# A change to a kernel

A Trainium2 kernel in raw Bass. Each change is traced through the code before it is run; then its result is given, and at the end why.

## The inputs

From the reference program:

~~~python
D_MODEL = 1024
BATCH = 1
SEQ = 512
DEPTH = 2
N_MEM = 256
EPS = 1e-6
HEAD_DIM = 128
RET_HEADS = D_MODEL // (2 * HEAD_DIM)
RET_DK = HEAD_DIM
RET_DV = HEAD_DIM
RET_CHUNK = 128
ROPE_BASE = 10000.0
HG_HEADS = D_MODEL // (2 * HEAD_DIM)
HG_DK = HEAD_DIM
HG_DV = HEAD_DIM
HG_CHUNK = 64
F_FLOOR = 1e-6
DSA_HEADS = D_MODEL // HEAD_DIM
DSA_HD = HEAD_DIM
DSA_BRANCHES = ((128, 1), (512, 4), (2048, 16))
DSA_BLOCK = 128
REL_BUCKETS = 32
REL_MAX_DIST = 2048
XA_HEADS = 4
XA_HD = D_MODEL // XA_HEADS
D_FF = ((8 * D_MODEL // 3 + 127) // 128) * 128
CONV_W = 3
N_EVEN = (DEPTH + 1) // 2
N_ODD = DEPTH // 2
EV_SIZES = (RET_HEADS * RET_DK, RET_HEADS * RET_DK, RET_HEADS * RET_DV, RET_HEADS * RET_DV,
            HG_HEADS * HG_DK, HG_HEADS * HG_DK, HG_HEADS * HG_DV, HG_HEADS * HG_DV)
EV_IN = sum(EV_SIZES)
EV_OUT = RET_HEADS * RET_DV + HG_HEADS * HG_DV
OD_IN = 3 * DSA_HEADS * DSA_HD
OD_OUT = DSA_HEADS * DSA_HD
HEAD_DIM_2 = 64
D_ATTN = D_MODEL // 2
def setup_inputs(seed=0):
    out = dict(first_inputs(seed))
    for name, value in second_inputs(seed + 1).items():
        if name != "x":
            out[name + "_2"] = value
    return out
def setup_inputs(seed=0):
    import zlib
    import numpy as np
    out = dict(_drawn_inputs(seed))
    spreads = {}
    factors = {'ev_ret_norm_g': 3.48,
     'ev_hg_norm_g': 3.3,
     'od_q_norm_g': 8.0,
     'od_k_norm_g': 8.0,
     'xa_norm_g': 8.0,
     'xa_mem_norm_g': 6.813,
     'xa_q_norm_g': 8.0,
     'xa_k_norm_g': 8.0,
     'ffn_conv_b': 4.454,
     'q_norm_g_2': 21.444,
     'k_norm_g_2': 8.0,
     'norm_ffn_g_2': 3.242,
     'pool_scale_2': 3.101}
    for name, (base, spread) in spreads.items():
        noise = np.random.default_rng([zlib.crc32(name.encode()), seed]).standard_normal(out[name].shape)
        drawn = base * np.exp(spread * noise) if base else spread * noise
        out[name] = jnp.asarray(drawn.astype(out[name].dtype))
    for name, factor in factors.items():
        out[name] = (out[name] * factor).astype(out[name].dtype)
    return out
~~~

## The kernel

This version passes the check below. Parts that the changes do not touch are left out, as marked.

~~~python
import contextlib
import math
import numpy as np
import concourse.bass as bass
from concourse import mybir
F32 = mybir.dt.float32
F32R = mybir.dt.float32r
I32 = mybir.dt.int32
ALU = mybir.AluOpType
ACT = mybir.ActivationFunctionType
AX = mybir.AxisListType
P = 128
# ... lines 13 to 15 left out
KT = D // P
ST = S // P
FT = 22
# ... lines 19 to 23 left out
for _name, _n in (("mix", KT), ("xa", KT), ("mem", KT), ("xq", 2), ("xk", 2), ("ffn", KT),
                  ("cw", 3 * FT), ("cb", FT)):
# ... lines 26 to 32 left out
for _name, _n in (("mix", KT), ("q", 1), ("k", 1), ("cw", 6), ("ps", KT), ("ffn", KT)):
    P2[_name] = (sum(n for _, n in P2.values()), _n)
P2_N = sum(n for _, n in P2.values())
UNITS_1 = (70, 66)
# ... lines 37 to 50 stand in the diff
def freed(idx):
    held = [n for n in range(idx) if SLOTS[n] == SLOTS[idx]]
    return held[-1] + 1 if held else max(n for n in range(NP) if SLOTS[n] == SLOTS[idx]) + 1 - NP
FILL_V1, FILL_V2, FILL_V3, FILL_O = (0, 1), (2, 3, 5, 7), (9, 11, 13, 15), (18, 22, 26, 30, 34, 36)
# ... lines 55 to 67 left out
def tables():
# ... lines 69 to 86 left out
    pool = np.stack([np.repeat(1.0 / np.minimum(t[None, :] + 1, windows[i][:, None]), half, 0)
# ... lines 88 to 104 left out
class Pos:
    def __init__(self):
        self.base, self.off = 0, 0
    @property
    def v(self):
        return self.base + self.off
# ... lines 111 to 116 left out
class Counts:
    def __init__(self, eng, chain_sem=None):
        self.eng, self.sem = eng, chain_sem
        self.job = Pos()
        self.unit = Pos()
        self.piece = Pos()
        self.ar = Pos()
        self.sq = Pos()
        self.stat = Pos()
        self.bc = Pos()
        self.nrm = Pos()
        self.rw = Pos()
        self.sm = Pos()
        self.row = Pos()
        self.lay = Pos()
        self.hd = Pos()
        self.mg = Pos()
        self.mh = Pos()
# ... lines 135 to 141 stand in the diff
                    "row": self.row, "lay": self.lay,
                    "hd": self.hd, "mg": self.mg, "mh": self.mh, "pv": self.pv, "chain": self.chain,
                    "p7": self.p7, "s7": self.s7, "e7": self.e7, "k7": self.k7, "xt": self.xt}
    def link(self, ins):
# ... lines 146 to 149 left out
    def repeat(self, n, **per):
        before = {k: (pos.base, pos.off) for k, pos in self.all.items()}
        with self.eng.Fori(0, n) as i:
            for k, pos in self.all.items():
                if per.get(k, 0):
                    pos.base = pos.base + i * per[k]
            yield i
        for k, (base, off) in before.items():
            pos = self.all[k]
            grew = pos.off - off
            assert grew in (0, per.get(k, 0)), (k, grew, per.get(k, 0))
            pos.base, pos.off = base, off + n * grew
    def layers(self, n, **per):
        before = {k: (pos.base, pos.off) for k, pos in self.all.items()}
        for i in range(n):
            for k, pos in self.all.items():
                pos.base, pos.off = before[k][0] + i * per.get(k, 0), before[k][1]
            yield i
            for k, (base, off) in before.items():
                grew = self.all[k].off - off
                assert i == n - 1 or grew in (0, per.get(k, 0)), (k, grew, per.get(k, 0))
def program(nc, a, out, scratch):
    ctx = contextlib.ExitStack()
    with ctx:
        WS_T = 44
        base = (nc.sbuf_base + 31) // 32 * 32
        ws = ctx.enter_context(nc.sbuf_tensor("ws", [P, WS_T, S], F32))
        assert nc.sbuf_base - base == WS_T * S * 4
        wsr = nc.alloc_sbuf_tensor_at("wsr", [P, WS_T, S], F32R, offset=base)
# ... lines 179 to 188 left out
        wL = sb("wL", [P, 2, UNIT], F32R)
        assert nc.sbuf_base - wl_at == 2 * UNIT * 4
        wl_raw = nc.alloc_sbuf_tensor_at("wl_raw", [P, 2, UNIT], F32, offset=wl_at)
        sq = sb("sq", [P, 2, 2, S])
# ... lines 193 to 199 left out
        rbt = hmask[:, 0:4, :].rearrange("p a b -> p (a b)")
# ... lines 201 to 222 left out
        G = ctx.enter_context(nc.psum_tensor("G", [P, 4, S], F32))
        psS = ctx.enter_context(nc.psum_tensor("psS", [P, 2, S], F32))
# ... lines 225 to 236 left out
        rb_pair = rbt.unsqueeze(1).to_broadcast([P, 2, S])
# ... lines 238 to 244 left out
        at = 0
        for half in (8, 16, 32, 64, 128):
            n = S // half
            sums[half] = ws[:, SD + 2, at:at + 4 * n].rearrange("p (h n) -> p h n", h=4)
            at += 4 * n
        hsx1 = flat(SX1, 2).rearrange("p (h m c) -> p h m c", h=4, m=2)
        memt = [flat(at, 4).rearrange("p (k c) -> p k c", c=M) for at in MEMT]
        kx = flat(KX, 4).rearrange("p (k c) -> p k c", c=M)
        mH = [wsr[:, at:at + 4, :].rearrange("p a b -> p (a b)").rearrange("p (k c) -> p k c", c=M) for at in MH]
        mL = [wsr[:, at:at + 4, :].rearrange("p a b -> p (a b)").rearrange("p (k c) -> p k c", c=M) for at in ML]
# ... lines 255 to 259 left out
        aH, aL = wsr[:, 0:FT, :], wsr[:, FT:2 * FT, :]
        hidden_raw = ws[:, FT:2 * FT, :]
        def tiles4(t, k):
            return t[:, k:k + 2, :].rearrange("p a (b c) -> p (a b) c", c=256)
        xn = ws[:, 28:36, :]
        xb = {(i, s): xn[:, 4 * i:4 * i + 4, 256 * s:256 * s + 256] for i in range(2) for s in range(2)}
        sums_t = {n: tiles4(ws, 36 + 2 * (n - 1)) for n in (1, 2, 3, 4)}
        X_SRC = {"11": xb[0, 0], "21": xb[1, 0], "22": xb[1, 1], "t1": sums_t[1], "t2": sums_t[2], "t3": sums_t[3],
                 "t4": sums_t[4]}
        X_OF = {1: "11", 2: "21", 3: "22", 4: "t4", 5: "t1", 6: "t2", 7: "t3"}
        XH, XL = {}, {}
        for n, name in enumerate(("11", "21", "t1")):
# ... lines 272 to 274 left out
        def piece(w, idx):
            s_ = SLOTS[idx]
# ... lines 277 to 279 left out
        def operand7(idx):
            p = "gu".index(PRODUCTS[idx][0])
            n = PRODUCTS[idx][1]
            if n == 5:
                return piece(wl_raw, idx)
            return part(p, *{1: (0, 0), 2: (0, 1), 3: (0, 1), 4: (1, 1), 6: (0, 0), 7: (1, 0)}[n])
        REGION = {("g", 1): G[:, 0, 0:256], ("g", 5): G[:, 1, 0:256], ("g", 2): psS[:, 1, 0:256],
                  ("u", 1): G[:, 2, 0:256], ("u", 5): G[:, 3, 0:256], ("u", 2): psT[:, 1, 0:256]}
        INTO = {1: 1, 6: 1, 7: 1, 4: 1, 2: 2, 5: 5, 3: 5}
        left, right = slice(0, 256), slice(256, 512)
# ... lines 290 to 296 left out
        job_done, job_free, piece_done = sem("job_done"), sem("job_free"), sem("piece_done")
# ... lines 298 to 302 left out
        taps_ready, prod_ready = sem("taps_ready"), sem("prod_ready")
# ... lines 304 to 336 left out
        prod7, round7, low7, sum7 = sem("prod7"), sem("round7"), sem("low7"), sem("sum7")
        add7, save7 = sem("add7"), sem("save7")
        xn_ready, xt_ready, xh_ready, xl_ready = sem("xn_ready"), sem("xt_ready"), sem("xh_ready"), sem("xl_ready")
# ... lines 340 to 342 left out
        JOBS_ALL = sum(JOBS_1) + 2 * JOBS_2
# ... lines 344 to 346 left out
        def colx(name, i, n=1):
            o = PX[name][0] + i
            return parx[:, o:o + n]
        def col2(name, i, n=1):
# ... lines 351 to 357 stand in the diff
        def _(sp):
            half = UNIT // 2
            def load_x(m):
                sp.dma_start(x[:, 2 * m:2 * m + 2, :], a["x"][:, 2 * m:2 * m + 2, :]).then_inc(x_in[m], 16)
# ... lines 362 to 369 left out
            for dst, s_ in ((parx[:], a["parx"]), (par2[:], a["par2"]), (fb[:], a["fb"]),
                            (causal[:], a["causal"]), (hmask[:], a["hg_masks"])):
                sp.dma_start(dst, s_).then_inc(par_in, 16)
# ... lines 373 to 375 left out
            for l in range(2):
                first = l * UNITS_2 + sum(UNITS_1)
# ... lines 378 to 388 left out
                with sp.Fori(len(ORDER_2) // 2, UNITS_2 // 2) as i:
# ... lines 390 to 401 left out
        def _(pe):
# ... lines 403 to 407 left out
            def end_job(mm):
                mm.then_inc(job_done, 1)
                c.job.off += 1
            def passes(o, w0, w1, op, k, cols, first, last, swap=False, u=None):
                u = c.unit.p if u is None else u
                for n, (w, h) in enumerate(((wH, op[0]), (wH, op[1]), (wL, op[0]))):
                    wt, mv = w[:, u, w0:w1], h[:, k, cols]
                    mm = pe.matmul(o, mv if swap else wt, wt if swap else mv,
                                   start=first and n == 0, stop=last and n == 2)
                return mm
            def two_tiles(op, kts, ncol=256, a0=0, w=S, first=True, last=True, operand=None):
                for i, k in enumerate(kts):
                    if operand:
                        operand(k)
                    for t in range(2):
                        w0 = i * ncol + (a0 + t) * P
                        mm = passes(G[:, c.job.p * 2 + t, 0:w], w0, w0 + P, op, k, slice(0, w),
                                    first and i == 0, last and i == len(kts) - 1)
# ... lines 426 to 441 left out
            def normed(k):
                pe.wait_ge(nl_ready, c.nrm.v + k + 1)
            def stats(kind, m, ntt=ST, npairs=4, st=st, added=None):
                if m == 0:
                    wait(pe, ms_ready, c.stat.v)
# ... lines 447 to 476 left out
            def total():
                pe.wait_ge(sum_ready, c.sm.v + 1)
                wait(pe, ms_ready, c.stat.v)
# ... lines 480 to 486 left out
            def spread(w=S, o=None, pair=False):
                pe.wait_ge(cols_ready, c.bc.v + 1)
# ... lines 489 to 498 left out
            def last_tiles(op, pieces):
                take_job()
                take_unit()
                two_tiles(op, pieces[0], last=False).then_inc(piece_done, 1)
# ... lines 503 to 511 left out
            def residual(op, pieces=None, mem=False, operand=None, begun=None, final=False):
                for jj in range(4):
# ... lines 514 to 520 left out
                    else:
                        take_job()
                        for n, kts in enumerate(pieces):
                            take_unit()
                            mm = two_tiles(op, kts, first=n == 0, last=n == len(pieces) - 1,
# ... lines 526 to 528 left out
                            else:
                                mm.then_inc(piece_done, 1)
                                c.piece.off += 1
# ... lines 532 to 534 left out
            def first_jobs(spread_out=True, halves_in=False, keys=False):
                def first(k):
                    if halves_in and k == 4:
                        take_unit()
                    pe.wait_ge(rl_ready, c.rw.v + k + 1)
# ... lines 540 to 553 left out
                c.rw.off += 8
# ... lines 555 to 613 left out
            def seven(first=False):
                needs = {2: 0, 4: 1, 8: 2, 9: 3, 12: 4}
                for idx, (of, n) in enumerate(PRODUCTS):
                    if first and idx in (0, 2):
                        pe.wait_ge(job_free, c.job.v + (1 if idx == 0 else 2))
# ... lines 619 to 627 stand in the diff
                        pe.wait_ge(save7, c.k7.v + 6)
                    elif idx in (4, 8, 9, 12):
                        pe.wait_ge(add7, c.e7.v + needs[idx])
                    pe.wait_ge(low7, c.p7.v - NP + behind(idx))
                    o = REGION[of, INTO[n]]
                    high, low = XH[X_OF[n]], XL[X_OF[n]]
                    for k in range(4):
                        for m, (w, h) in enumerate(((wH, high), (wH, low), (wL, high))):
                            mm = pe.matmul(o, piece(w, idx)[:, k, :], h[:, k, :],
                                           start=(n in (1, 2, 5) and k == 0 and m == 0), stop=(k == 3 and m == 2),
                                           skip_group_check=True)
# ... lines 639 to 652 stand in the diff
                def hidden(k):
                    if k == 0:
                        pe.wait_ge(save7, c.k7.v)
                        pe.wait_ge(add7, c.e7.v)
                    if k % 2 == 0:
                        pe.wait_ge(ffn_ready, c.hd.v + (k // 2 + 2))
                residual(a_op, operand=hidden, pieces=(range(0, 8), range(8, 16), range(16, 22)), final=final)
                c.hd.off += FT // 2
            def ffn(final=False):
                first_jobs()
                with c.repeat(FT // 2 - 1, job=2, unit=2):
                    plain(h_op)
                    plain(h_op)
                def hidden(k):
                    if k % 2 == 0:
                        pe.wait_ge(ffn_ready, c.hd.v + (k // 2 + 2))
                residual(a_op, operand=hidden, pieces=(range(0, 8), range(8, 16), range(16, 22)), final=final)
                c.hd.off += FT // 2
# ... lines 671 to 673 left out
            def bias_rows(part):
                if part == 0:
                    pe.wait_ge(b33_in, 32)
                    pe.wait_ge(b33_mask, 1)
                    pe.wait_ge(ms_ready, c.stat.v)
# ... lines 679 to 686 left out
            for l in range(2):
                if l == 0:
# ... lines 689 to 752 left out
                    for lev in range(8):
                        for h in range(4):
# ... lines 755 to 760 left out
                            if n == 0:
                                pe.wait_ge(ms_ready, c.stat.v)
# ... lines 763 to 840 left out
                else:
# ... lines 842 to 906 left out
                    pe.wait_ge(ms_ready, c.stat.v)
# ... lines 908 to 960 left out
                for j in range(4):
                    plain(h_op, operand=normed if j == 0 else None)
                    spread(w=M)
                    if j:
                        pe.wait_ge(ms_ready, c.stat.v)
# ... lines 966 to 995 left out
            for l in c.layers(2, **LAYER):
# ... lines 997 to 1042 left out
                def key_norm():
                    pe.wait_ge(ms_ready, c.stat.v)
# ... lines 1045 to 1077 left out
                pe.wait_ge(ms_ready, c.stat.v)
                before = c.job.v
                for d in range(16 + 2):
# ... lines 1081 to 1102 left out
                    if r >= 0:
# ... lines 1104 to 1106 left out
                        elif r == 16:
                            pe.wait_ge(job_free, values)
                            pe.wait_ge(ms_ready, c.stat.v)
# ... lines 1110 to 1122 left out
                for jj, bank in enumerate((None, psS, psT, None)):
                    if bank is None:
                        take_job()
                    for t in range(2):
                        o = 2 * jj + t
                        dst = G[:, c.job.p * 2 + t, :] if bank is None else bank[:, t, :]
# ... lines 1129 to 1159 left out
        def _(act):
            c = Counts(act, act_chain)
            activation = nc.scalar.activation
            def split(done=job_done, count=None):
                g = c.unit
                act.wait_ge(raw_in[g.p], (g.base + (g.off - g.p)) * 8 + 16)
                if count is not None:
                    act.wait_ge(done, count)
                activation(wH[:, g.p, :], raw[:, g.p, :], ACT.Copy).then_inc(wh_ready, 1)
                g.off += 1
            def step(read=None, unit=True):
                act.wait_ge(job_done, c.job.v + 1)
# ... lines 1172 to 1188 left out
            def store(dst, func):
                def read(g):
                    activation(dst, g, func).then_inc(act_read, 1)
# ... lines 1192 to 1199 left out
            def residual(pieces=False, mem=None, gain=None, begun=False, final=False):
# ... lines 1201 to 1204 left out
                for jj in range(4):
                    if pieces:
                        for n in range(1 if final and jj == 3 else 2):
                            act.wait_ge(piece_done, c.piece.v + 1)
                            c.piece.off += 1
                            split(piece_done, c.piece.v)
                    if final:
                        if jj < 3:
                            c.job.off += 1
                            act.wait_ge(job_done, c.job.v)
                            split(job_done, c.job.v)
# ... lines 1216 to 1218 left out
                    if gain:
                        for k in (2 * jj, 2 * jj + 1):
                            activation(hH[:, k, :], x[:, k, :], ACT.Identity, scale=gain(k)).then_inc(rh_ready, 1)
                            c.rw.off += 1
                    square(x[:, 2 * jj:2 * jj + 2, :])
                    split(job_done, c.job.v)
# ... lines 1225 to 1250 left out
            def copy_rows(pt, at=lambda r: (r // ST, r % ST), n=None):
                def copy(r):
                    h, qt = at(r)
# ... lines 1254 to 1257 left out
            def ffn(l, gain, final=False):
                def pair_step(i):
                    if l is not None:
                        c.job.off += 1
                        split(job_done, c.job.v)
                        act.wait_ge(job_free, c.job.v + 2)
                        for t in range(2):
                            ins = activation(sq[:, 0, t, :], tn[:, t, :], ACT.Identity,
                                             bias=par1[:, l, bass.ds(i * 2 + (P1["cb"][0] + t), 1)],
                                             scale=par1[:, l, bass.ds(i * 2 + (P1["cw"][0] + 2 * FT + t), 1)])
                        ins.then_inc(act_y, 1)
                    else:
# ... lines 1270 to 1272 left out
                        split(job_done, c.job.v)
                    if l is not None:
                        act.wait_ge(taps_ready, c.hd.v + 1)
                        activation(sq[:, 0], sq[:, 0], ACT.Gelu_apprx_tanh).then_inc(act_g, 1)
                    act.wait_ge(prod_ready, c.hd.v + 1)
                    activation(aH[:, bass.ds(i * 2, 2), :], sq[:, 1], ACT.Copy).then_inc(ffn_h, 1)
                    c.job.off += 1
                    c.hd.off += 1
                    split(job_done, c.job.v)
                with c.repeat(FT // 2, job=2, unit=2, hd=1) as i:
                    pair_step(i)
                act.wait_ge(ffn_ready, c.hd.v + 1)
                residual(pieces=True, gain=gain, final=final)
            def ffn7(gain, final=False):
                sums_of = {3: 1, 4: 3, 7: 2, 11: 4, 6: 5, 8: 7, 10: 6, 12: 8}
                def round_(idx, ahead=0):
                    at = ahead
                    if idx in (0, 2):
                        p = idx // 2
                        act.wait_ge(raw_in[p], (c.unit.base + (c.unit.off + 2 * at)) * 8 + 16)
                    if idx in sums_of:
                        act.wait_ge(sum7, c.s7.v + (8 * at + sums_of[idx]))
# ... lines 1295 to 1301 stand in the diff
                    of, n = PRODUCTS[m]
                    act.wait_ge(prod7, c.p7.v + (m + 1))
                    if m == 1:
                        act.wait_ge(add7, c.e7.v)
# ... lines 1306 to 1312 stand in the diff
                    if 2 * i + 1 >= 10:
                        act.wait_ge(prod7, c.p7.v + 7)
                    activation(aH[:, 2 * i:2 * i + 2, :], hidden_raw[:, 2 * i:2 * i + 2, :], ACT.Copy).then_inc(ffn_h, 1)
                def x_high(names):
                    for name in names:
                        if name[0] == "t":
                            act.wait_ge(xt_ready, c.xt.v * 4 + int(name[1]))
# ... lines 1320 to 1338 stand in the diff
                        if m == 9:
                            act.wait_ge(add7, c.e7.v + 3)
                            act.wait_ge(prod7, c.p7.v + 10)
                            activation(sq[:, 0, 1, right], tn[:, 1, right], ACT.Silu)
                            activation(sq[:, 0, 1, left], REGION["g", 1], ACT.Silu).then_inc(save7, 1)
                        elif m == 12:
                            act.wait_ge(add7, c.e7.v + 5)
                            activation(sq[:, 0, 0, :], tn[:, 0, :], ACT.Silu).then_inc(act_g, 1)
# ... lines 1347 to 1358 stand in the diff
                    if i < FIRST_7 - 1:
                        split(job_done, c.job.v)
                        c.job.off += 1
                        split(job_done, c.job.v)
# ... lines 1363 to 1378 stand in the diff
                c.p7.off -= NP
                for i in range(4, PAIRS):
                    hidden_high(i)
                c.p7.off += NP
                c.xt.off += 1
                c.hd.off += PAIRS
                residual(pieces=True, gain=gain, final=final)
            half = UNIT // 2
            def chunk(m):
                act.wait_ge(x_in[m], 16)
                for k in (2 * m, 2 * m + 1):
                    activation(hH[:, k, :], x[:, k, :], ACT.Identity, scale=col1(0, "mix", k)).then_inc(rh_ready, 1)
                    c.rw.off += 1
# ... lines 1392 to 1410 left out
            split()
# ... lines 1412 to 1421 left out
            def in_place(at, func):
                act.wait_ge(job_free, c.job.v + 2)
                store(ws[:, at:at + 2, :], func)(ws[:, at:at + 2, :])
# ... lines 1425 to 1535 left out
            for l in c.layers(2, chain=2, **LAYER):
# ... lines 1537 to 1549 left out
                def half_square(t):
                    act.wait_ge(job_done, c.job.v + 1)
# ... lines 1552 to 1631 left out
        def _(dve):
            c = Counts(dve, dve_chain)
            V = nc.vector
            def split():
                g = c.unit
                dve.wait_ge(wh_ready, g.v + 1)
                V.tensor_tensor(wL[:, g.p, :], raw[:, g.p, :], wH[:, g.p, :].bitcast(F32), ALU.subtract)\
                    .then_inc(wl_ready, 1)
                g.off += 1
            def split_part(q):
# ... lines 1642 to 1644 left out
                at = slice(q * 512, q * 512 + 512)
# ... lines 1646 to 1649 left out
            def step(read=None, unit=True, act_too=False):
                dve.wait_ge(job_done, c.job.v + 1)
# ... lines 1652 to 1663 left out
            def store(dst, form=lambda g: g, mul=None):
                def read(g):
                    if mul is None:
                        V.tensor_copy(dst, form(g)).then_inc(job_free, 1)
                    else:
                        V.tensor_scalar(dst, form(g), mul, None, ALU.mult).then_inc(job_free, 1)
# ... lines 1670 to 1680 left out
            def rstd(pairs, cols, count):
# ... lines 1682 to 1685 left out
                dve.wait_ge(rs_ready, c.stat.v)
# ... lines 1687 to 1710 left out
            def rstd_raw_scaled(dst, dup):
# ... lines 1712 to 1714 left out
                dve.wait_ge(rs_ready, c.stat.v)
# ... lines 1716 to 1724 left out
            def rstd_part_scaled(dst):
                dve.wait_ge(rs_ready, c.stat.v)
                d = dst.rearrange("p (n c) -> p n c", n=2)
                c.link(V.tensor_tensor(d, d, rbc[:, 0:8].unsqueeze(1).to_broadcast([P, 2, 8]), ALU.mult))
            def spread_rms():
                dve.wait_ge(rb_ready, c.bc.v)
# ... lines 1731 to 1738 left out
            def scaled(dst):
                def read(g):
                    V.tensor_tensor(dst, g, rb_pair, ALU.mult).then_inc(job_free, 1)
                return read
            def columns(first, n=ST):
                wait(dve, rb_ready, c.bc.v - 1)
                V.tensor_copy(wide[:, c.bc.p, 0:n], rsb[:, first:first + n]).then_inc(cols_ready, 1)
                c.bc.off += 1
            def column_pairs(first):
                wait(dve, rb_ready, c.bc.v - 1)
# ... lines 1749 to 1751 left out
            def norm(src, gain, w=S, tiles=range(KT)):
                dve.wait_ge(rb_ready, c.bc.v)
# ... lines 1754 to 1759 left out
            def half_step(read, unit=False):
                dve.wait_ge(job_done, c.job.v + 1)
# ... lines 1762 to 1770 left out
            def residual(pieces=False, mem=None, gain=None, begun=False, final=False):
                for jj in range(4):
# ... lines 1773 to 1775 left out
                    if pieces:
                        split()
                        split()
# ... lines 1779 to 1786 left out
                    if final:
                        split()
                        continue
                    if gain:
                        for k in (2 * jj, 2 * jj + 1):
                            dve.wait_ge(rh_ready, c.rw.v + 1)
                            V.scalar_tensor_tensor(hL[:, k, :], x[:, k, :], gain(k), hH[:, k, :].bitcast(F32),
                                                   ALU.mult, ALU.subtract).then_inc(rl_ready, 1)
                            c.rw.off += 1
                    if mem == 0 and jj == 0:
                        split()
# ... lines 1798 to 1800 left out
                    else:
                        fold(jj)
                        split()
                    if mem == 1 and jj == 0:
                        wait(dve, rb_ready, c.bc.v - 1)
                        V.tensor_copy(wide[:, c.bc.p, 0:2], mrs).then_inc(cols_ready, 1)
                        c.bc.off += 1
# ... lines 1808 to 1837 left out
            def ffn(l, gain, before=None, final=False):
                def pair_step(i):
                    step(scaled(tn[:]), unit=False)
                    split()
                    if l is not None:
                        dve.wait_ge(act_y, c.hd.v + 1)
                        for tap, lag in ((1, 1), (0, 2)):
                            for t in range(2):
                                w = par1[:, l, bass.ds(i * 2 + (P1["cw"][0] + tap * FT + t), 1)]
# ... lines 1847 to 1851 left out
                    dve.wait_ge(ffn_ready, c.hd.v + 1)
                    step(scaled(sq[:, 1]), unit=False)
                    dve.wait_ge(act_g, c.hd.v + 1)
                    dve.wait_ge(job_free, c.job.v + 2)
                    V.tensor_tensor(sq[:, 1], sq[:, 1], sq[:, 0], ALU.mult).then_inc(prod_ready, 1)
                    c.hd.off += 1
                    split()
# ... lines 1859 to 1864 left out
                with c.repeat(FT // 2, job=2, unit=2, hd=1, chain=per_chain) as i:
# ... lines 1866 to 1869 left out
            def ffn7(normed, gain, before=None, final=False):
                def low(idx, ahead=0):
                    dve.wait_ge(round7, c.p7.v + (NP * ahead - NP + behind(idx)))
                    if idx in (3, 6):
# ... lines 1874 to 1880 stand in the diff
                    dve.wait_ge(xh_ready, c.xt.v * 7 + n)
                    if name[0] == "t":
                        dve.wait_ge(xt_ready, c.xt.v * 4 + int(name[1]))
                    V.tensor_tensor(XL[name], X_SRC[name], XH[name].bitcast(F32), ALU.subtract).then_inc(xl_ready, 1)
                def hidden_low(i):
                    dve.wait_ge(ffn_h, c.hd.v + (i + 1))
                    V.tensor_tensor(aL[:, 2 * i:2 * i + 2, :], hidden_raw[:, 2 * i:2 * i + 2, :], aH[:, 2 * i:2 * i + 2, :].bitcast(F32),
                                    ALU.subtract).then_inc(ffn_ready, 1)
                def add(m):
                    of = "u" if m in (5, 10, 12) else "g"
                    to = sq[:, 1] if of == "u" else tn
                    n, r, t, at, saved = {1: (1, 1, 0, left, 1), 5: (5, 1, 0, left, 4), 7: (7, 1, 1, right, 2),
                                          10: (10, 1, 1, right, 5), 11: (11, 5, 0, right, 3), 12: (12, 5, 0, right, 6)}[m]
                    dve.wait_ge(prod7, c.p7.v + (n + 1))
                    dve.wait_ge(save7, c.k7.v + saved)
                    V.tensor_tensor(to[:, t, at], to[:, t, at], REGION[of, r], ALU.add).then_inc(add7, 1)
# ... lines 1897 to 1906 stand in the diff
                    for m in range(NP):
                        if m in (2, 6):
                            add(m - 1)
                        elif m in (7, 10, 11, 12):
# ... lines 1911 to 1939 stand in the diff
                    dve.wait_ge(job_free, c.job.v + 2)
                    dve.wait_ge(act_g, c.hd.v)
                    V.tensor_tensor(hidden_raw[:, 2 * i:2 * i + 2, :], sq[:, 1], sq[:, 0], ALU.mult).then_inc(prod_ready, 1)
                rstd(4, ST, D)
# ... lines 1944 to 1947 left out
                hd0 = c.hd.off
                def hidden_low_at(i):
                    was = c.hd.off
                    c.hd.off = hd0
# ... lines 1952 to 1982 stand in the diff
                c.unit.off += 1
                split()
                for i in range(3, PAIRS):
                    hidden_low_at(i)
                c.xt.off += 1
# ... lines 1988 to 1991 left out
                c.link(V.tensor_copy(pc[:], params.rearrange("p a b -> p (a b)")))
                V.tensor_copy(fbc[:], forget)
                V.tensor_scalar(gqk[:, 5:6], col2("q", 0), col2("k", 0), 64 ** -0.5, ALU.mult, ALU.mult)
# ... lines 1995 to 2001 stand in the diff
            V.memset(halves[0:64, 0:1], 1.0).then_inc(consts, 1)
            V.memset(halves[64:P, 1:2], 1.0).then_inc(consts, 1)
            def bias_rows(part):
# ... lines 2005 to 2040 left out
            def low(m):
                dve.wait_ge(x_in[m], 16)
                for k in (2 * m, 2 * m + 1):
                    dve.wait_ge(rh_ready, c.rw.v + 1)
                    V.scalar_tensor_tensor(hL[:, k, :], x[:, k, :], col1(0, "mix", k), hH[:, k, :].bitcast(F32),
                                           ALU.mult, ALU.subtract).then_inc(rl_ready, 1)
                    c.rw.off += 1
            dve.wait_ge(g_in, 16)
            low(0)
# ... lines 2050 to 2052 left out
            low(1)
# ... lines 2054 to 2058 left out
            low(2)
            fold(2)
            low(3)
            fold(3)
            split()
# ... lines 2064 to 2068 left out
            dve.wait_ge(rb_ready, c.bc.v)
# ... lines 2070 to 2072 left out
            for l in range(2):
                if l == 0:
                    def rotary(dst):
                        def read(g):
                            p0, p1 = slice(0, 64), slice(64, P)
                            V.tensor_tensor(dst, g, rot_c.unsqueeze(1).to_broadcast([P, 2, S]), ALU.mult)
# ... lines 2079 to 2082 left out
                            c.link(V.tensor_tensor(dst, dst, tn[:], ALU.add))
                        return read
                    rb0 = tn[:, 0, :]
                    def by_rb(at):
                        def read(g):
                            V.tensor_tensor(ws[:, at:at + 2, :], g, rb0.unsqueeze(1).to_broadcast([P, 2, S]), ALU.mult)\
# ... lines 2089 to 2167 left out
                    def head_norm(src, gain, gate, to=None):
# ... lines 2169 to 2171 left out
                        for h in range(4):
                            if h < 3:
                                columns(4 * h + 4)
                            dve.wait_ge(rb_ready, c.bc.v - (1 if h < 3 else 0))
# ... lines 2176 to 2256 left out
                else:
                    rstd(4, ST, D)
                    by_token(1)
                    for j in range(9):
# ... lines 2261 to 2276 left out
                        if 5 <= j <= 8:
                            dve.wait_ge(rb_ready, c.bc.v)
# ... lines 2279 to 2370 left out
                def query_norm(j):
                    dve.wait_ge(sq_used, c.sq.v + j + 1)
                    at = st if j < 2 else G[:, pv_slot * 2 + j - 2, :]
# ... lines 2374 to 2378 left out
                for j in range(3):
# ... lines 2380 to 2382 left out
                    dve.wait_ge(rb_ready, c.bc.v - 1)
# ... lines 2384 to 2394 left out
                def between(s_):
                    if s_ == 0:
                        dve.wait_ge(rb_ready, c.bc.v)
# ... lines 2398 to 2418 left out
            for l in c.layers(2, chain=CHAIN_2, **LAYER):
# ... lines 2420 to 2446 left out
                dve.wait_ge(rb_ready, c.bc.v)
# ... lines 2448 to 2450 left out
                dve.wait_ge(rb_ready, c.bc.v)
# ... lines 2452 to 2467 left out
                def half(read, unit=False):
                    dve.wait_ge(job_done, c.job.v + 1)
# ... lines 2470 to 2493 left out
                def half_keys(t):
                    k_ = ws[:, FK + 2 + t, :]
                    dve.wait_ge(rb_ready, c.bc.v)
# ... lines 2497 to 2644 left out
        def _(pool):
# ... lines 2646 to 2652 left out
            W.affine_select(out=ident[:], in_=ident[:], compare_op=ALU.not_equal, fill=1.0, base=0,
                            pattern=[[-1, P]], channel_multiplier=1).then_inc(consts, 1)
            pool.wait_ge(consts, 5)
            def rstd(dst, cols, at=0):
                pool.wait_ge(ms_ready, c.stat.v + 1)
                W.tensor_tensor(dst[:, at:at + cols], ms[:, at:at + cols], neghalf[:].to_broadcast([P, cols]), ALU.pow)\
                    .then_inc(rs_ready, 1)
                c.stat.off += 1
# ... lines 2661 to 2671 left out
            def ffn():
                with c.repeat(FT // 2, hd=1) as i:
                    pool.wait_ge(ffn_h, c.hd.v + 1)
                    W.tensor_tensor(aL[:, bass.ds(i * 2, 2), :], sq[:, 1], aH[:, bass.ds(i * 2, 2), :].bitcast(F32),
                                    ALU.subtract).then_inc(ffn_ready, 1)
                    c.hd.off += 1
            def ffn7():
                def minus(dst, a_, b_, op=ALU.subtract):
                    c.s7.off += 1
                    W.tensor_tensor(dst, a_, b_, op).then_inc(sum7, 1)
                def sums_of(p, s1):
# ... lines 2683 to 2691 stand in the diff
                    minus(a21, a11, a21)
                    pool.wait_ge(low7, c.p7.v - NP + first)
                    minus(a11, s1, a11)
# ... lines 2695 to 2702 stand in the diff
                W.tensor_tensor(sums_t[1], xb[0, 1], xb[0, 0], ALU.subtract).then_inc(xt_ready, 1)
                pool.wait_ge(xt_ready, c.xt.v * 4 + 1)
                W.tensor_tensor(sums_t[2], xb[1, 1], sums_t[1], ALU.subtract).then_inc(xt_ready, 1)
                W.tensor_tensor(sums_t[3], xb[1, 1], xb[0, 1], ALU.subtract).then_inc(xt_ready, 1)
# ... lines 2707 to 2713 stand in the diff
                c.hd.off += PAIRS
            def level_sums():
                pool.wait_ge(tn_ready, c.nrm.v + 4)
                pool.wait_ge(t4_ready, 1)
# ... lines 2718 to 2748 left out
            c.sq.off, c.bc.off, c.row.off, c.piece.off = 0, 0, 0, 0
            for l in c.layers(2, chain=CHAIN_P, p7=SEVEN * NP, s7=SEVEN * 8, xt=1, job=JOBS_2, stat=6, hd=FT // 2, lay=1, mg=8, mh=4):
# ... lines 2751 to 2766 left out
                c.job.off += 4 + 2 * FIRST_7 + 4
# ... lines 2768 to 2831 left out
~~~

## The check

Each version is built for the chip and then run in the instruction-level simulator with its race detector on. The run must end, and the outputs must be finite and agree with the reference within bounds. A version can fail by a data race, a semaphore race, a deadlock, NaN or inf, wrong values, a read of memory that it has not written, or a refusal by the build. The simulator fills memory that was never written with NaN and refuses most reads of bytes that still belong to an earlier tile.

## Change 1, to the kernel above

~~~diff
--- before.py
+++ after.py
@@ -37,14 +37,14 @@
 UNITS_2 = 64
 N_UNITS = sum(UNITS_1) + 2 * UNITS_2
 JOBS_1 = (68, 66)
-JOBS_2 = 54
+JOBS_2 = 56
 PAIRS = FT // 2
-FIRST_7 = 2
+FIRST_7 = 3
 MID_7 = PAIRS - FIRST_7 - 2
 PRODUCTS = (("g", 1), ("g", 2), ("u", 1), ("g", 5), ("g", 6), ("u", 2), ("u", 5), ("g", 7), ("u", 6), ("g", 4), ("u", 7),
             ("g", 3), ("u", 3), ("u", 4))
-SLOTS = (0, 1, 2, 3, 4, 5, 6, 0, 1, 2, 3, 7, 4, 5)
-MADE = (0, 1, 2, 3, 4, 5, 7, 11, 6, 9, 8, 10, 12, 13)
+SLOTS = (1, 2, 3, 0, 4, 5, 7, 6, 1, 2, 4, 3, 5, 6)
+MADE = (0, 1, 3, 2, 4, 5, 7, 6, 8, 9, 11, 10, 12, 13)
 NP = len(PRODUCTS)
 def behind(idx):
     return MADE.index(idx) + 1
@@ -135,7 +135,7 @@
         self.pv = Pos()
         self.chain = Pos()
         self.p7, self.s7, self.e7, self.k7 = Pos(), Pos(), Pos(), Pos()
-        self.p7.base, self.e7.base, self.k7.base = NP, 7, 7
+        self.p7.base, self.e7.base, self.k7.base = NP, 7, 8
         self.xt = Pos()
         self.all = {"job": self.job, "unit": self.unit, "piece": self.piece, "ar": self.ar, "sq": self.sq,
                     "stat": self.stat, "bc": self.bc, "nrm": self.nrm, "rw": self.rw, "sm": self.sm,
@@ -351,7 +351,7 @@
             o = P2[name][0] + i
             return pc[:, o:o + n]
         SEVEN = PAIRS - FIRST_7
-        LAYER = dict(p7=SEVEN * NP, s7=SEVEN * 8, e7=SEVEN * 7, k7=SEVEN * 7, xt=1, job=JOBS_2, unit=UNITS_2, sq=12, stat=6, bc=6, row=32, rw=16, sm=2, hd=FT // 2, piece=8,
+        LAYER = dict(p7=SEVEN * NP, s7=SEVEN * 8, e7=SEVEN * 7, k7=SEVEN * 8, xt=1, job=JOBS_2, unit=UNITS_2, sq=12, stat=6, bc=6, row=32, rw=16, sm=2, hd=FT // 2, piece=8,
                      lay=1, ar=14, mg=8, mh=4, pv=4)
         block = ctx.enter_context(nc.Block())
         @block.sync
@@ -619,9 +619,10 @@
                     if first and idx in (0, 1, 3, 4, 7, 9, 11):
                         pe.wait_ge(xl_ready, c.xt.v * 7 + {0: 1, 1: 2, 3: 3, 4: 4, 7: 5, 9: 6, 11: 7}[idx])
                     if idx == 0:
+                        pe.wait_ge(save7, c.k7.v - 1)
+                    elif idx == 2:
                         pe.wait_ge(save7, c.k7.v)
-                    elif idx == 2:
-                        pe.wait_ge(add7, c.e7.v)
+                        pe.wait_ge(add7, c.e7.v - 1)
                     elif idx == 7:
                         pe.wait_ge(save7, c.k7.v + 3)
                     elif idx == 10:
@@ -639,14 +640,14 @@
                     mm.then_inc(prod7, 1)
                 c.p7.off += NP
                 c.e7.off += 7
-                c.k7.off += 7
+                c.k7.off += 8
                 c.unit.off += 2
             def ffn7(final=False):
                 first_jobs()
                 for n in range(2 * FIRST_7 - 2):
                     plain(h_op)
                 seven(first=True)
-                with c.repeat(MID_7, p7=NP, e7=7, k7=7, unit=2):
+                with c.repeat(MID_7, p7=NP, e7=7, k7=8, unit=2):
                     seven()
                 seven()
                 c.xt.off += 1
@@ -1295,7 +1296,7 @@
                     act.wait_ge(prod7, c.p7.v + (NP * at + freed(idx)))
                     ins = activation(piece(wH, idx), operand7(idx), ACT.Copy)
                     ins.then_inc(round7, 1)
-                    if idx in (9, 13):
+                    if idx in (11, 13):
                         act.wait_ge(round7, c.p7.v + (NP * at - NP + behind(idx)))
                         activation(tick[:, 1:2], neghalf[:], ACT.Copy).then_inc(wh_ready, 1)
                 def save(m):
@@ -1306,7 +1307,7 @@
                     elif m == 5:
                         act.wait_ge(add7, c.e7.v + 1)
                     to = tn if of == "g" else sq[:, 1]
-                    t, at = {2: (0, left), 5: (1, right), 6: (0, right)}[n]
+                    t, at = {2: (0, left), 5: (1, right), 6: (0, right), 4: (1, left)}[n]
                     activation(to[:, t, at], REGION[of, INTO[n]], ACT.Copy).then_inc(save7, 1)
                 def hidden_high(i):
                     act.wait_ge(prod_ready, c.hd.v + (i + 1))
@@ -1320,19 +1321,18 @@
                         activation(XH[name], X_SRC[name], ACT.Copy).then_inc(xh_ready, 1)
                 def seven(i, last=False):
                     for m in range(NP):
-                        if m in (1, 3, 4, 5, 6, 8):
+                        if m in (1, 3, 4, 5, 6, 8, 13):
                             save(m)
-                        for idx in {0: (5, 7), 1: (11,), 2: (6, 9), 3: (8,), 4: (10,), 5: (12, 13)}.get(m, ()):
+                        for idx in {0: (7, 6), 1: (8,), 2: (9,), 3: (11,), 5: (10, 12), 8: (13,)}.get(m, ()):
                             round_(idx)
                         if not last:
-                            for idx in {9: (0, 1), 12: (2, 3), 13: (4,)}.get(m, ()):
+                            for idx in {9: (0, 1), 10: (3,), 12: (2, 4), 13: (5,)}.get(m, ()):
                                 round_(idx, 1)
-                        elif m in (6, 7, 9):
-                            hidden_high({6: 0, 7: 1, 9: 2}[m])
-                        elif m == 10:
+                        elif m in (6, 7, 9, 10):
+                            hidden_high({6: 0, 7: 1, 9: 2, 10: 3}[m])
+                        elif m == 11:
                             c.unit.off += 2
-                            split(prod7, c.p7.v + 11)
-                            hidden_high(3)
+                            split(prod7, c.p7.v + 12)
                         elif m == 13:
                             split(prod7, c.p7.v + NP)
                             c.unit.off -= 4
@@ -1347,12 +1347,12 @@
                     c.unit.off += 2
                     c.p7.off += NP
                     c.e7.off += 7
-                    c.k7.off += 7
+                    c.k7.off += 8
                     c.s7.off += 8
                 for i in range(FIRST_7):
                     if i == FIRST_7 - 1:
                         act.wait_ge(xn_ready, c.xt.v + 1)
-                        x_high(("11", "21"))
+                        x_high(("11", "21", "t1"))
                     act.wait_ge(job_free, c.job.v + 3)
                     activation(sq[:, 0], tn[:], ACT.Silu).then_inc(act_g, 1)
                     c.job.off += 1
@@ -1363,16 +1363,15 @@
                     else:
                         c.job.off += 1
                 act.wait_ge(job_done, c.job.v - 1)
-                for idx in (0, 1, 2):
+                for idx in (0, 1, 3, 2):
                     round_(idx)
-                x_high(("t1",))
-                round_(3)
                 act.wait_ge(job_done, c.job.v)
+                round_(4)
                 x_high(("t2",))
-                round_(4)
+                round_(5)
                 x_high(("t3", "t4", "22"))
                 seven(FIRST_7)
-                with c.repeat(MID_7, p7=NP, e7=7, k7=7, s7=8, unit=2):
+                with c.repeat(MID_7, p7=NP, e7=7, k7=8, s7=8, unit=2):
                     seven(FIRST_7)
                 seven(FIRST_7, last=True)
                 c.unit.off += 2
@@ -1874,7 +1873,7 @@
                         dve.wait_ge(sum7, c.s7.v + (8 * ahead + (3 if idx == 3 else 7)))
                     V.tensor_tensor(piece(wL, idx), operand7(idx), piece(wH, idx).bitcast(F32), ALU.subtract)\
                         .then_inc(low7, 1)
-                    if idx in (9, 13):
+                    if idx in (11, 13):
                         dve.wait_ge(low7, c.p7.v + (NP * ahead - NP + behind(idx)))
                         V.memset(tick[:, 0:1], 0.0).then_inc(wl_ready, 1)
                 def x_low(n, name):
@@ -1897,10 +1896,8 @@
                 def product(dst):
                     dve.wait_ge(act_g, c.hd.v + 1)
                     dve.wait_ge(add7, c.e7.v + 6)
-                    V.tensor_tensor(dst[:, 0, :], sq[:, 1, 0, :], sq[:, 0, 0, :], ALU.mult)
-                    V.tensor_tensor(dst[:, 1, right], sq[:, 1, 1, right], sq[:, 0, 1, right], ALU.mult)
-                    dve.wait_ge(prod7, c.p7.v + NP)
-                    V.tensor_tensor(dst[:, 1, left], REGION["u", 1], sq[:, 0, 1, left], ALU.mult).then_inc(add7, 1)
+                    dve.wait_ge(save7, c.k7.v + 8)
+                    V.tensor_tensor(dst, sq[:, 1], sq[:, 0], ALU.mult).then_inc(add7, 1)
                     dve.wait_ge(add7, c.e7.v + 7)
                     V.memset(tick[:, 0:1], 0.0).then_inc(prod_ready, 1)
                 def seven(dst, first=False, last=False):
@@ -1911,29 +1908,24 @@
                             add(m)
                         if first and m == 0:
                             plain_product(FIRST_7 - 1)
-                        for idx in {0: (5,), 1: (7,), 2: (11,), 3: (6, 9), 4: (8,), 5: (10,), 6: (12, 13)}.get(m, ()):
+                        for idx in {0: (7,), 1: (6,), 2: (8,), 3: (9,), 4: (11,), 6: (10, 12), 8: (13,)}.get(m, ()):
                             low(idx)
                         if first and m in (1, 3, 5):
                             x_low(*{1: (5, "t3"), 3: (6, "t4"), 5: (7, "22")}[m])
-                        if not last and m == 10:
-                            low(0, 1)
-                            low(1, 1)
-                        if not last and m == 13:
-                            low(2, 1)
+                        if not last:
+                            for idx in {9: (0, 1), 11: (3,), 12: (2, 4), 13: (5,)}.get(m, ()):
+                                low(idx, 1)
                         if last and m in (7, 8, 9):
                             hidden_low_at({7: 0, 8: 1, 9: 2}[m])
-                        if last and m == 11:
+                        if last and m == 12:
                             c.unit.off += 2
                             split()
                             c.unit.off -= 3
                     product(dst)
-                    if not last:
-                        low(3, 1)
-                        low(4, 1)
                     c.unit.off += 2
                     c.p7.off += NP
                     c.e7.off += 7
-                    c.k7.off += 7
+                    c.k7.off += 8
                     c.s7.off += 8
                     c.hd.off += 1
                 def plain_product(i):
@@ -1952,31 +1944,34 @@
                     hidden_low(i)
                     c.hd.off = was
                 for i in range(FIRST_7 - 1):
+                    if i == FIRST_7 - 2:
+                        for k in range(KT):
+                            ins = V.scalar_tensor_tensor(xn[:, k, :], x[:, k, :], normed(k), rbt, ALU.mult, ALU.mult)
+                        ins.then_inc(xn_ready, 1)
                     step(scaled(tn[:]), unit=False)
                     split()
+                    if i:
+                        dve.wait_ge(prod_ready, c.hd.v)
                     step(scaled(sq[:, 1]), unit=False)
                     c.hd.off += 1
                     plain_product(i)
                     split()
-                for k in range(KT):
-                    ins = V.scalar_tensor_tensor(xn[:, k, :], x[:, k, :], normed(k), rbt, ALU.mult, ALU.mult)
-                ins.then_inc(xn_ready, 1)
                 dve.wait_ge(xn_ready, c.xt.v + 1)
                 x_low(1, "11")
                 x_low(2, "21")
+                x_low(3, "t1")
                 step(scaled(tn[:]), unit=False)
-                for idx in (0, 1, 2):
+                for idx in (0, 1, 3, 2):
                     low(idx)
-                x_low(3, "t1")
                 c.hd.off += 1
                 dve.wait_ge(prod_ready, c.hd.v - 1)
                 step(scaled(sq[:, 1]), unit=False)
-                low(3)
+                low(4)
                 x_low(4, "t2")
-                low(4)
+                low(5)
                 i = FIRST_7
                 seven(hidden_raw[:, 2 * i:2 * i + 2, :], first=True)
-                with c.repeat(MID_7, p7=NP, e7=7, k7=7, s7=8, unit=2, hd=1) as i:
+                with c.repeat(MID_7, p7=NP, e7=7, k7=8, s7=8, unit=2, hd=1) as i:
                     seven(hidden_raw[:, bass.ds(i * 2 + (2 * FIRST_7 + 2), 2), :])
                 i = PAIRS - 1
                 seven(hidden_raw[:, 2 * i:2 * i + 2, :], last=True)
@@ -1995,7 +1990,7 @@
             dve.sem_inc(job_free, 2)
             dve.sem_inc(prod7, NP)
             dve.sem_inc(add7, 7)
-            dve.sem_inc(save7, 7)
+            dve.sem_inc(save7, 8)
             dve.sem_inc(ffn_ready, 1)
             V.memset(rb33[32:33, :], MASKED).then_inc(b33_mask, 1)
             c.link(V.memset(halves[:], 0.0))
@@ -2683,9 +2678,9 @@
                     a11, a12, a21, a22 = part(p, 0, 0), part(p, 0, 1), part(p, 1, 0), part(p, 1, 1)
                     first, second = (1, 2) if p == 0 else (behind(2), behind(5))
                     if p == 0:
-                        pool.wait_ge(prod7, c.p7.v - NP + 11)
+                        pool.wait_ge(prod7, c.p7.v - NP + 4)
                     else:
-                        pool.wait_ge(prod7, c.p7.v + 1)
+                        pool.wait_ge(prod7, c.p7.v - NP + 7)
                     pool.wait_ge(round7, c.p7.v - NP + first)
                     minus(s1, a21, a22, ALU.add)
                     pool.wait_ge(sum7, c.s7.v)
@@ -2695,8 +2690,10 @@
                     pool.wait_ge(low7, c.p7.v - NP + second)
                     pool.wait_ge(sum7, c.s7.v)
                     minus(a12, a12, a11)
-                def seven():
+                def seven(first=False):
                     sums_of(0, piece(wl_raw, 3))
+                    if first:
+                        pool.wait_ge(job_done, c.job.v + (4 + 2 * FIRST_7))
                     sums_of(1, piece(wl_raw, 6))
                     c.p7.off += NP
                 pool.wait_ge(xn_ready, c.xt.v + 1)
@@ -2707,7 +2704,7 @@
                 pool.wait_ge(xt_ready, c.xt.v * 4 + 2)
                 W.tensor_tensor(sums_t[4], xb[1, 0], sums_t[2], ALU.subtract).then_inc(xt_ready, 1)
                 c.xt.off += 1
-                seven()
+                seven(first=True)
                 with c.repeat(MID_7, p7=NP, s7=8):
                     seven()
                 seven()
~~~

### Trace

1. Hunks in order.
 - Constants: JOBS_2 54→56, FIRST_7 2→3, new SLOTS and MADE.
 - k7 base 7→8 and LAYER k7=SEVEN*8.
 - PE: product 0 waits save7 k7−1; product 2 waits save7 k7 and add7 e7−1; strides become 8.
 - ACT: unit tick moves from idx 9 to 11. save(13) is added, from u1 (G bank 2) to sq[:,1,1,left]. Round schedule, last-trip split, and x_high("t1") move.
 - DVE: tick, low schedule, one-instruction product, earlier xn, extra prod_ready wait, earlier x_low("t1").
 - Start-up: sem_inc(save7, 8).
 - Pool: prod7 waits for the sums become 4 and 7 of the previous trip; a job_done wait is added on the first trip.

2. Counts. PAIRS=11, so there are 3 plain pairs, 8 sevens and MID_7=6. Units: 6+16=22. Two more jobs give 56. Destinations: pair 3 first, `i * 2 + (2 * FIRST_7 + 2)` gives tiles 8 to 18 (pairs 4 to 9), pair 10 last. Plain splits: jobs 1 and 2 are split earlier, i=0 and i=1 split four more, six in all. `2 * FIRST_7 - 2` = 4 plain jobs follow the first two. These agree, and the job parity of the G slots is kept.

3. Order. behind: 0→1, 1→2, 3→3, 2→4, 4→5, 5→6, 7→7, 6→8, 8→9, 9→10, 11→11, 10→12, 12→13, 13→14. ACT issues 0,1 | 3 | 2,4 | 5 ahead, then 7,6 | 8 | 9 | 11 | 10,12 | 13. DVE issues 0,1 | 3 | 2,4 | 5, then 7 | 6 | 8 | 9 | 11 | 10,12 | 13. The prologue gives 0,1,3,2,4,5 on both. All equal MADE, so every round7 and low7 value names the right piece.

4. Slots. Holders: slot 0 {3}, 1 {0,8}, 2 {1,9}, 3 {2,11}, 4 {4,10}, 5 {5,12}, 6 {7,13}, 7 {6}. freed(8)=1, freed(9)=2, freed(11)=3, freed(10)=5, freed(12)=6, freed(13)=8; ahead, idx 0 needs p7+9, idx 1 +10, idx 3 +4, idx 2 +12, idx 4 +11, idx 5 +13. Each is the previous holder's product. DVE writes wL only after round7, which inherits that wait.

5. Pool's in-place buffers. s1 for g is wl slot 0: prior product 3 is count 4, as waited. s1 for u is slot 7: prior product 6 is count 7, as waited. DVE low(3) and low(6) keep their waits on sum 3 and sum 7, so s1 is not overwritten before Pool's read. Raw a11 is overwritten only after low7 1 or 4, and a12 after 2 or 6; those match behind(0), behind(2), behind(1), behind(5).

6. First trip: can Pool overwrite wL while plain jobs still read it? Slot 0 lies in unit 0. Pool waits for round7 ≥ 1, and ACT's round 0 follows `job_done, c.job.v - 1`. Slot 7 lies in unit 1, where the old wait on the first product gave cover. The added `pool.wait_ge(job_done, c.job.v + (4 + 2 * FIRST_7))` covers it, counting 4 residual jobs and 6 plain jobs, in agreement with the later `c.job.off += 4 + 2 * FIRST_7 + 4`. The call site of ffn7 is left out, so the base is read from that sum. ACT's rounds 4 and 5 (slots 4, 5) follow job_done of the last job; rounds 0,1,3,2 touch only slots 1,2,0,3.

7. Raw reload ticks. In MADE the last g piece is 11 and the last u piece is 13. Pool's last reads of raw are sums 4 and 8, which rounds 11 and 12 wait for. The ticks are at the right pieces on both engines.

8. save7. Trip order: g2, g5, g6, u2, u5, u6, silu from g1, u4: eight. Product 7 needs 3, product 10 needs 6, unchanged. Product 0 of the next trip needs k7−1, the seventh, the last reader of G bank 0. Product 2 restarts u1 after the eighth. Its add7 e7−1 covers add(11) and add(12), the last reads of banks 1 and 3, before products 3 and 6. Initial values 8 and 7 satisfy 7, 8 and 6 on trip one, and product 0 and 2 also wait job_free there. Does ACT's bank 2 read meet a DVE read? add(10) is required by product 12, hence precedes product 13 and save(13).

9. sq[:,1,1,left] was last read by the previous product; `add7, c.e7.v` at save(1) orders that from the second trip on, and on the first trip `add7, c.e7.v + 1` at save(5) does, since add(1) comes behind the plain product on DVE. The new product reads all of sq[:,1] and sq[:,0]: adds through e7+6, act_g, and save7 k7+8 cover left and right halves of both tiles. save(13) needs mapping n=4, which is (1, left), on REGION u1. That is the quarter formerly taken straight from PSUM.

10. Cycle search. DVE m=8 low(13) needs round 13, which follows save(8) (product 8), which needs add(5) at DVE m=6: earlier. ACT m=9 rounds 0,1 need products 8 and 9; product 9 needs add(7) at DVE m=7. ACT m=10 round 3 needs Pool's next sum 1, which needs round 0. DVE m=11 low(3) needs next sum 3, which needs low(0) from m=9. Product 13 needs low 14 only. ACT m=12 and 13 rounds need products 11, 10 and 12. DVE m=13 low(5) waits for save(13) and round 5, while the product comes afterwards. No loop.

11. First-trip cycles. Round 6 needs sum 5, which needs round7 4 and the last plain job; round 8 needs sum 7, which needs low7 4; round 12 needs sum 8, which needs low7 6. All lie in the prologue. Product 7 needs x_low 5 at DVE m=1, 9 needs 6 at m=3, 11 needs 7 at m=5. None follows its own consumer.

12. Early xn and t1. xn is ws 28:36, the plain raw results are 22 to 27, no overlap; it still comes after pair 0. Pair 3's product writes 28 and 29, but x_low("22"), the last reader of xn, comes before it through xl_ready, which PE's product 11 waits for, and prod7, which DVE's add(11) waits for, and the x_high and Pool reads come before through xh_ready and xt_ready. The order of xh_ready stays 11, 21, t1, t2. On DVE `prod_ready, c.hd.v` at i=1 is the layer's first count, already produced by pair 0.

13. Last trip. Split of unit 0 after product 11 (count 12): holders of slots 0 to 3 end with 3, 8, 9, 11. Unit 1 waits for all 14. DVE's split follows through wh_ready. hidden_high(3) at m=10 comes after save(8), so products 0 to 6 are done; ACT offsets +2, +1, +1, −4 return to zero, DVE's +2, +1, −3 too.

14. No fault was found. The riskiest new access is Pool's first write to wl slot 7, closed by the added job_done wait, whose base rests on an unprinted call site. The next is the early product 0, closed by save7 k7−1. The forecast is a pass.

Verdict before the run: it passes the check (chance of passing: 86 in 100).

### Result

The version passed the check. It also gave the right result on a Trainium2 chip.

## Why change 1 passed

A near version read memory that it had not written, or went out of bounds:

~~~text
RuntimeError: Attempt to read data for sbuf tensor wL (id: 13) accessed memory that's potentially conflicting with
  - wl_raw_50 (line 191, 
~~~

From that version to this one:

~~~diff
--- before.py
+++ after.py
@@ -2691,6 +2691,8 @@
                     pool.wait_ge(sum7, c.s7.v)
                     minus(a12, a12, a11)
-                def seven():
+                def seven(first=False):
                     sums_of(0, piece(wl_raw, 3))
+                    if first:
+                        pool.wait_ge(job_done, c.job.v + (4 + 2 * FIRST_7))
                     sums_of(1, piece(wl_raw, 6))
                     c.p7.off += NP
@@ -2703,5 +2705,5 @@
                 W.tensor_tensor(sums_t[4], xb[1, 0], sums_t[2], ALU.subtract).then_inc(xt_ready, 1)
                 c.xt.off += 1
-                seven()
+                seven(first=True)
                 with c.repeat(MID_7, p7=NP, s7=8):
                     seven()
~~~

The easiest place to break was Pool's first write for u on the first trip. `SLOTS` now puts piece 6 in slot 7 of `wl_raw`, the same bytes as `wL`, and the second `wL` unit still serves the last plain job.

The earlier kernel made Pool wait for `c.p7.v + 1`. That count needs the first Strassen-like product, which PE issues after every plain job, so the plain reads of `wL` were over. The new wait, `c.p7.v - NP + 7`, is met on the first trip by the start-up `dve.sem_inc(prod7, NP)`. The round7 wait `first`, 4 for u, does not help: ACT makes rounds 0, 1, 3, 2 after `act.wait_ge(job_done, c.job.v - 1)`, one job short of the last.

The added `pool.wait_ge(job_done, c.job.v + (4 + 2 * FIRST_7))` closes that gap. In later trips the count of 7 means that product 6, the slot's previous reader, has finished.

The near version differs only in this wait and its `first=True`. Its message names a read of `wL` against `wl_raw`, which fits; the reader is likely the last plain matmul, since the message does not name the instruction. The rule comes from the code's aliasing and the message. For slot 0, in the first unit, the ACT wait through round7 is enough.

The trace in hindsight. Step 6 decided it: it asked whether Pool could overwrite `wL` under a plain job, and found that the removed wait on the first product had given the cover and that the added job_done wait restores it. The near version's run confirms that the danger was real.

One doubt rested on left-out lines. Step 6 took the base of `c.job.v` at the unprinted call of Pool's `ffn7`, reading it from `c.job.off += 4 + 2 * FIRST_7 + 4`; step 12 took the place of XH "t1" from an unprinted loop. The pass in the simulator shows no conflict at either place there, and the chip run gave the right result.

To carry over. When a slot table moves a scratch piece and its wait is turned back to the previous trip, check the first trip, where a start-up increment meets that wait: find what else keeps the write behind the last reader from the earlier phase of the aliased buffer.
